# Four-layer sequence model with mixed attention, recurrence, MLP and product-key experts

A Trainium2 kernel in Tile, and a series of changes to it. Each change is traced through the code, then its result is given.

The residual `s.x` stays in SBUF as two groups of 128 tokens by 1024 columns, and four layers read it through `norm_T` and add into it. Weights stream through `ring`: `load_w` loads `raw` by DMA, ScalarE rounds it to `hi`, VectorE forms the remainder `lo`, and `mm3` runs three FP32r matmuls per product. PSUM is two pools of four one-bank tiles, `pmm` for short projections and `psm` for small results and for the four accumulators of `acc4`. `weave` interleaves generators in program order, while Tile derives the semaphores from tile accesses and frees a slot after all accessors of its tile. In `peer`, `act` holds 128 by 256 activations per partition, gated by one-hot matmuls, and its upper end serves as scratch through `arena`.

## The inputs

The reference program's inputs, by name, type and shape:

~~~text
x: float32 [1, 256, 1024]
positions: int32 [1, 256]
attn_norm_g: float32 [2, 1024]
w_in: float32 [2, 1024, 8932]
rwkv_mu: float32 [2, 1696]
rwkv_w0: float32 [2, 512]
rwkv_w2: float32 [2, 32, 512]
rwkv_a0: float32 [2, 512]
rwkv_a2: float32 [2, 32, 512]
rwkv_g2: float32 [2, 96, 512]
rwkv_k_k: float32 [2, 512]
rwkv_k_a: float32 [2, 512]
rwkv_r_k: float32 [2, 512]
rwkv_ln_g: float32 [2, 512]
rwkv_ln_b: float32 [2, 512]
pool_w: float32 [2, 4, 128, 128]
pool_scale: float32 [2, 512]
ret_gn_g: float32 [2, 512]
gate_b: float32 [2, 4, 1024]
w_branch: float32 [2, 4, 512, 1024]
w_out: float32 [2, 1024, 1024]
mlp_norm_g: float32 [2, 1024]
mlp_up: float32 [2, 1024, 4096]
mlp_down: float32 [2, 4096, 1024]
final_norm_g: float32 [1024]
c_2: float32 [1, 1024]
positions_2: int32 [1, 256]
mod_w_2: float32 [2, 1024, 6144]
mod_b_2: float32 [2, 6144]
norm_mix_2: float32 [2, 1024]
norm_ffn_2: float32 [2, 1024]
hy_w_in_2: float32 [1, 1024, 3592]
gdn_conv_2: float32 [1, 4, 1536]
gdn_a_log_2: float32 [1, 4]
gdn_dt_bias_2: float32 [1, 4]
gdn_o_norm_2: float32 [1, 128]
hy_w_out_2: float32 [1, 1024, 1024]
mla_w_in_2: float32 [1, 1024, 832]
mla_q_norm_2: float32 [1, 512]
mla_kv_norm_2: float32 [1, 256]
mla_w_uq_2: float32 [1, 512, 1536]
mla_w_ukv_2: float32 [1, 256, 2048]
mla_w_out_2: float32 [1, 1024, 1024]
peer_w_q_2: float32 [2, 1024, 2048]
peer_sub_keys_2: float32 [2, 8, 2, 128, 128]
peer_u_2: float32 [2, 16384, 1024]
peer_v_2: float32 [2, 16384, 1024]
final_norm_2: float32 [1024]
~~~

## The kernel

This version passes the check below. Parts that the changes do not touch are left out, as marked.

~~~python
import math
from contextlib import ExitStack
import numpy as np
import concourse.bacc as _bacc
import concourse.bass as bass
import concourse.tile as tile
from concourse import mybir
from concourse.bass_utils import run_bass_kernel_spmd
import concourse._compat as _compat
def _quiet(*args, **kwargs):
    pass
_compat.warn_once_per_call_stack = _quiet
_compat.log.warn_once_per_call_stack = _quiet
try:
    bass.log.warn_once_per_call_stack = _quiet
except Exception:
    pass
F = mybir.dt.float32
R = mybir.dt.float32r
I32 = mybir.dt.int32
U32 = mybir.dt.uint32
U8 = mybir.dt.uint8
AF = mybir.ActivationFunctionType
OP = mybir.AluOpType
AX = mybir.AxisListType
PSUM = bass.MemoryType.PSUM
P = 128
S = 256
D = 1024
W = 512
KAPPA = math.exp(-0.5)
MAGIC = 12582912.0
NEG = -1e30
def chunks_f(w):
    k, n = w.shape
    return w.reshape(k // P, P, n // P, P).transpose(2, 1, 0, 3)
def chunks_t(w):
    k, n = w.shape
    return w.reshape(2, 4, P, n // 256, 256).transpose(3, 0, 2, 1, 4).reshape(-1, P, 4, 256)
def chunks_r(w):
    k, n = w.shape
    return w.reshape(k // P, P, n)
def cols(v):
    return v.reshape(-1, P).T
def inv_freqs():
    f = np.float32
    a = f(500000.0) ** (-np.arange(0, 16, 2, dtype=f) / f(16))
    r = f(1.0) / (f(10000.0) ** np.linspace(0.0, 1.0, 16, dtype=f))
    b = f(10000.0) ** (-np.arange(0, 128, 2, dtype=f) / f(128))
    c = f(10000.0) ** (-np.arange(0, 64, 2, dtype=f) / f(64))
    return [x.astype(f) for x in (a, r, b, c)]
def constants():
# ... lines 53 to 78 left out
    freq = np.tile(np.concatenate(inv_freqs())[None, :], (P, 1))
    iota = np.tile(p[None, :], (P, 1))
# ... lines 81 to 83 left out
    ui = (p[None, :] >= p[:, None])
    m4 = np.stack([up, ui, up, ui], 1)
    lev = []
    for j in range(7):
        b = 1 << j
        bt, bs = p[:, None] // b, p[None, :] // b
        lev.append((bt % 2 == 1) & (bs == bt - 1))
    masks = np.concatenate([m4.reshape(P, -1), np.stack(lev, 1).reshape(P, -1)], 1).astype(np.float32)
    def flat(d):
        offs, arrs, o = {}, [], 0
        for k, v in d.items():
            v = v.reshape(P, -1)
            offs[k] = (o, v.shape[1])
            o += v.shape[1]
            arrs.append(v)
        return offs, np.ascontiguousarray(np.concatenate(arrs, 1).astype(np.float32))
    return flat(parts), flat(late), masks
(COFF, CARR), (LOFF, LARR), MARR = constants()
MERGE = (2, 3, 0, 1)
def _lay(names):
    o, out = 0, {}
    for n, w in names:
        out[n] = (o, w)
        o += w
    out["_n"] = o
    return out
# ... lines 110 to 112 left out
def pack(a):
    f = np.ascontiguousarray
    o = {}
    L = 2
# ... lines 117 to 200 left out
class K:
    def __init__(s, ctx, tc, I, O, upto):
        s.ctx, s.tc, s.nc, s.I, s.O, s.upto = ctx, tc, tc.nc, I, O, upto
        s.n = 0
        s.dbg = {}
        s.xs_alloc = s.nt_alloc = None
    def pool(s, name, bufs=1, space=None, ctx=None):
        kw = dict(space=space) if space is not None else {}
        return (ctx or s.ctx).enter_context(s.tc.tile_pool(name=name, bufs=bufs, **kw))
    def t(s, pool, shape, dt=F, tag="t", bufs=None):
        s.n += 1
        kw = dict(bufs=bufs) if bufs is not None else {}
        return pool.tile(shape, dt, tag=tag, name=f"{tag}_{s.n}", **kw)
    def mm(s, shape=(P, 512)):
        return s.t(s.pmm, list(shape), F, "mm")
    def sm(s, shape=(P, 512)):
        return s.t(s.psm, list(shape), F, "sm")
    def load_w(s, src, shape):
        nc = s.nc
        n = 1
        for k in shape:
            n *= k
        raw = s.t(s.ring, [P, 1024], F, "raw", bufs=s.RAW)[:, :n]
        hi = s.t(s.ring, [P, 1024], R, "hi", bufs=s.HI)[:, :n]
        lo = s.t(s.ring, [P, 1024], R, "lo", bufs=s.HI)[:, :n]
        nc.sync.dma_start(raw, src)
        nc.scalar.copy(hi, raw)
        nc.vector.tensor_tensor(lo, raw, hi.bitcast(F), op=OP.subtract)
        v = lambda x: x.rearrange("p (a b) -> p a b", b=shape[-1]) if len(shape) == 2 else \
            x.rearrange("p (a b c) -> p a b c", b=shape[1], c=shape[2])
        return v(hi), v(lo)
    def mm3(s, out, lh, ll, rh, rl, start, stop):
        m = s.nc.tensor.matmul
        m(out, lh, rh, start=start, stop=False)
        m(out, lh, rl, start=False, stop=False)
        m(out, ll, rh, start=False, stop=stop)
    def split(s, hi, lo, src, eng=None):
        s.nc.scalar.copy(hi, src)
        s.nc.vector.tensor_tensor(lo, src, hi.bitcast(F), op=OP.subtract)
    def rsqrt(s, out, v, n, tmp):
        nc = s.nc
        nc.scalar.activation(out, v, AF.Ln)
        nc.scalar.activation(out, out, AF.Exp, scale=-0.5)
        nc.vector.tensor_tensor(tmp, out, out, op=OP.mult)
        nc.vector.tensor_tensor(tmp, tmp, v, op=OP.mult)
        nc.vector.tensor_scalar(tmp, tmp, -0.5, 1.5, op0=OP.mult, op1=OP.add)
        nc.vector.tensor_tensor(out, out, tmp, op=OP.mult)
    def setup(s):
        nc, I = s.nc, s.I
        s.RAW, s.HI = 4, 3
        s.pst = s.pool("pst")
        s.ring = s.pool("ring")
        s.pmm = s.pool("pmm", 4, PSUM)
        s.psm = s.pool("psm", 4, PSUM)
        s.x = s.t(s.pst, [P, 2, D], F, "x")
        nc.sync.dma_start(s.x, I["x"].rearrange("(t p) d -> p t d", p=P))
        cst = s.t(s.pst, [P, CARR.shape[1]], F, "cst")
        nc.sync.dma_start(cst, I["cst"])
        s.msk = s.t(s.pst, [P, MARR.shape[1]], U8, "msk")
        for i in range(2):
            mf = s.t(s.ring, [P, 1024], F, "raw", bufs=s.RAW)[:, :704]
            nc.sync.dma_start(mf, I["msk"][:, i * 704:(i + 1) * 704])
            nc.vector.tensor_copy(s.msk[:, i * 704:(i + 1) * 704], mf)
        s.c = {k: cst[:, o:o + n] for k, (o, n) in COFF.items()}
        s.ident = s.c["ident"]
        s.sel8 = s.c["sel8"].rearrange("p (b h) -> p b h", b=4)
        s.selg = s.c["selg"].rearrange("p (b h) -> p b h", b=8)
        s.selt8 = s.c["selt8"].rearrange("p (b h) -> p b h", b=4)
        s.mask4 = s.msk[:, :512]
        s.mlev = s.msk[:, 512:].rearrange("p (l c) -> p l c", l=7)
        s.ones = s.t(s.pst, [P, 1], F, "ones")
        nc.vector.memset(s.ones, 1.0)
        s.eps = {}
        for i, v in enumerate((1e-5, 1e-6, 64e-5)):
            s.eps[v] = s.t(s.pst, [P, 1], F, f"eps{i}")
            nc.vector.memset(s.eps[v], v)
        nf = COFF["freq"][1]
        pos = s.t(s.pst, [P, 2, 2], I32, "pos")
        nc.sync.dma_start(pos, I["pos"])
        posf = s.t(s.pst, [P, 2, 2], F, "posf")
        nc.vector.tensor_copy(posf, pos)
        s.cos = s.t(s.pst, [P, 2, nf], F, "cos")
        s.sin = s.t(s.pst, [P, 2, nf], F, "sin")
        with s.tc.tile_pool(name="rope", bufs=1) as rp:
            ang = s.t(rp, [P, 2, nf], F, "ang")
            q = s.t(rp, [P, 2, nf], F, "q")
            for t in range(2):
                nc.vector.tensor_scalar(ang[:, t, :24], s.c["freq"][:, :24], posf[:, 0, t:t + 1], None, op0=OP.mult)
                nc.vector.tensor_scalar(ang[:, t, 24:], s.c["freq"][:, 24:], posf[:, 1, t:t + 1], None, op0=OP.mult)
            c1 = 6.28125
            c2 = float(np.float32(2 * math.pi - c1) // np.float32(2.0 ** -22) * 2.0 ** -22)
            c2 = round((2 * math.pi - c1) * 2 ** 17) / 2.0 ** 17
            c3 = 2 * math.pi - c1 - c2
            nc.vector.tensor_scalar(q, ang, 1.0 / (2 * math.pi), MAGIC, op0=OP.mult, op1=OP.add)
            nc.vector.tensor_scalar(q, q, MAGIC, None, op0=OP.subtract)
            for c in (c1, c2, c3):
                nc.vector.scalar_tensor_tensor(ang, q, -c, ang, op0=OP.mult, op1=OP.add)
            lim = 3.1415925
            nc.vector.tensor_scalar(q, ang, lim, -lim, op0=OP.min, op1=OP.max)
            nc.scalar.activation(s.sin, q, AF.Sin)
            nc.vector.tensor_scalar(ang, ang, math.pi / 2, None, op0=OP.add)
            nc.vector.tensor_scalar(q, ang, math.pi, -2 * math.pi, op0=OP.is_gt, op1=OP.mult)
            nc.vector.tensor_tensor(ang, ang, q, op=OP.add)
            nc.vector.tensor_scalar(q, ang, lim, -lim, op0=OP.min, op1=OP.max)
            nc.scalar.activation(s.cos, q, AF.Sin)
    def rstd(s, pool, x, eps):
        nc = s.nc
        ss = s.t(pool, [P, 2], F, "ss", bufs=2)
        tmp = s.t(pool, [P, 2], F, "rt", bufs=2)
        out = s.t(pool, [P, 2], F, "rs", bufs=2)
        for t in range(2):
            junk = s.xs_alloc() if s.xs_alloc else s.t(pool, [P, D], F, "o4", bufs=s.O4)
            nc.scalar.activation(junk, x[:, t, :], AF.Square, accum_out=ss[:, t:t + 1])
        nc.vector.tensor_scalar(ss, ss, 1.0 / D, eps, op0=OP.mult, op1=OP.add)
        s.rsqrt(out, ss, 2, tmp)
        return out
    def norm_T(s, pool, eps, scale, bias=None):
        nc = s.nc
        rs = s.rstd(pool, s.x, eps)
        hi = s.t(s.pst, [P, 8, S], R, "hT", bufs=1)
        lo = s.t(s.pst, [P, 8, S], R, "lT", bufs=1)
        xs = []
        for t in range(2):
            y = s.xs_alloc() if s.xs_alloc else s.t(pool, [P, D], F, "o4", bufs=s.O4)
            nc.vector.tensor_scalar(y, s.x[:, t, :], rs[:, t:t + 1], None, op0=OP.mult)
            xs.append(y)
        for k2 in range(4):
            ps = s.mm((P, 2, S))
            for j in range(2):
                for t in range(2):
                    k = 2 * k2 + j
                    nc.tensor.transpose(ps[:, j, t * P:(t + 1) * P], xs[t][:, k * P:(k + 1) * P], s.ident)
            for j in range(2):
                k = 2 * k2 + j
                if bias is None:
                    nc.scalar.activation(hi[:, k, :], ps[:, j, :], AF.Copy, scale=scale[:, k:k + 1])
                    nc.vector.scalar_tensor_tensor(lo[:, k, :], ps[:, j, :], scale[:, k:k + 1],
                                                   hi[:, k, :].bitcast(F), op0=OP.mult, op1=OP.subtract)
                else:
                    y = s.nt_alloc() if s.nt_alloc else s.t(pool, [P, S], F, "nt", bufs=2)
                    nc.vector.tensor_scalar(y, ps[:, j, :], scale[:, k:k + 1], bias[:, k:k + 1],
                                            op0=OP.mult, op1=OP.add)
                    s.split(hi[:, k, :], lo[:, k, :], y)
        return hi, lo
    def proj_f(s, out, w, h):
        for k in range(8):
            s.mm3(out, w[0][:, k, :], w[1][:, k, :], h[0][:, k, :], h[1][:, k, :], k == 0, k == 7)
    def proj_t(s, out, w, h, t):
        for k in range(8):
            a, b = w[k // 4]
            sl = slice(t * P, (t + 1) * P)
            s.mm3(out, h[0][:, k, sl], h[1][:, k, sl], a[:, k % 4, :], b[:, k % 4, :], k == 0, k == 7)
    def block1(s):
        nc, I = s.nc, s.I
        with ExitStack() as ctx:
            s.b1 = s.pool("b1", ctx=ctx)
            late = s.t(s.b1, [P, LARR.shape[1]], F, "late")
            nc.sync.dma_start(late, I["cst1"])
            s.l = {k: late[:, o:o + n] for k, (o, n) in LOFF.items()}
            for l in range(2):
                s.layer1(l)
                if s.upto == f"b1l{l}":
                    return
            s.final(s.b1, "fin1", 1e-5)
    def final(s, pool, name, eps):
        nc = s.nc
        fw = s.t(pool, [P, D], F, "o4", bufs=s.O4)
        src = s.I[name]
        nc.sync.dma_start(fw, bass.AP(tensor=src.tensor, offset=src.offset, ap=[[0, P], [1, D]]))
        rs = s.rstd(pool, s.x, eps)
        for t in range(2):
            nc.vector.scalar_tensor_tensor(s.x[:, t, :], s.x[:, t, :], rs[:, t:t + 1], fw, op0=OP.mult, op1=OP.mult)
    def pvs(s, l):
        pv = s.t(s.b1, [P, PV1["_n"]], F, "pv", bufs=2)
        s.nc.sync.dma_start(pv, s.I["pv1"][l])
        return {k: pv[:, v[0]:v[0] + v[1]] for k, v in PV1.items() if k != "_n"}
    def weave(s, *gens):
        live = [[g, w, 0.0] for g, w in gens]
        while live:
            live.sort(key=lambda e: e[2])
            e = live[0]
            try:
                next(e[0])
                e[2] += e[1]
            except StopIteration:
                live.remove(e)
    def layer1(s, l):
# ... lines 388 to 393 left out
        s.lora(v, sm)
        s.mg = s.t(b1, [P, 8, S], F, "mg", bufs=1)
        o_b = s.o_pair()
        s.weave((s.rwkv(v, sm, o_b), s.SHARE[0]), (s.others(l, v, sm), s.SHARE[1]))
        for _ in s.merge(l, v, 3, o_b):
            pass
        items = []
        for i in range(2):
            mh = s.t(b1, [P, 4, S], R, "o4", bufs=s.O4)
            ml = s.t(b1, [P, 4, S], R, "o4", bufs=s.O4)
            for k in range(0, 4, 2):
                s.split(mh[:, k:k + 2, :], ml[:, k:k + 2, :], s.mg[:, 4 * i + k:4 * i + k + 2, :])
            items += [(mh[:, k, :], ml[:, k, :], I["wo"][l][4 * i + k]) for k in range(4)]
        s.rows_out(items)
        s.mlp(l, v)
    SHARE = (1.0, 4.0)
    def others(s, l, v, sm):
        for n, f in enumerate((lambda o: s.poolb(v, sm, o), lambda o: s.ret(v, o), s.dsa)):
            o = s.o_pair()
            yield from f(o)
            yield from s.merge(l, v, n, o)
    def f_chunk(s, i):
        return s.load_w(s.wf[i].rearrange("p a b -> p (a b)"), (8, P))
    def f_pair(s, i):
        ps = s.mm((P, 2, S))
        for j in range(2):
            s.proj_f(ps[:, j, :], s.f_chunk(i + j), s.h)
        return ps
    def t_cols(s, i):
        w = [s.load_w(s.wt[2 * i + j].rearrange("p a b -> p (a b)"), (4, 256)) for j in range(2)]
        out = []
        for t in range(2):
            ps = s.mm((P, 256))
            s.proj_t(ps, w, s.h, t)
            out.append(ps)
        return out
    def acc4(s):
        return [[s.sm() for n in range(2)] for t in range(2)]
    def rows_step(s, acc, ah, al, w, start, stop):
        for t in range(2):
            for n in range(2):
                s.mm3(acc[t][n], ah[:, t * P:(t + 1) * P], al[:, t * P:(t + 1) * P],
                      w[0][:, n * 512:(n + 1) * 512], w[1][:, n * 512:(n + 1) * 512], start, stop)
    def add_acc(s, acc, g=None, pool=None):
        nc = s.nc
        for t in range(2):
            for n in range(2):
                xs = s.x[:, t, n * 512:(n + 1) * 512]
                if g is None:
                    nc.vector.tensor_tensor(xs, xs, acc[t][n], op=OP.add)
                else:
                    y = s.t(pool, [P, 512], F, "o2", bufs=s.O2)
                    nc.vector.tensor_tensor(y, acc[t][n], g[:, n * 512:(n + 1) * 512], op=OP.mult)
                    nc.gpsimd.tensor_tensor(xs, xs, y, op=OP.add)
    def rows_out(s, items, g=None, pool=None):
        acc = s.acc4()
        n = len(items)
        for i, (ah, al, src) in enumerate(items):
            w = s.load_w(src, (1, 1024))
            s.rows_step(acc, ah, al, (w[0][:, 0, :], w[1][:, 0, :]), i == 0, i == n - 1)
        s.add_acc(acc, g, pool)
    def mlp(s, l, v):
        nc, I, b1 = s.nc, s.I, s.b1
        h = s.norm_T(b1, 1e-5, v["mn"])
        acc = s.acc4()
        q = []
        def down():
            j, ah, al = q.pop(0)
            for i in range(2):
                k = 2 * j + i
                w = s.load_w(I["dn"][l][k], (1, 1024))
                s.rows_step(acc, ah[:, i, :], al[:, i, :], (w[0][:, 0, :], w[1][:, 0, :]), k == 0, k == 31)
        for j in range(16):
            ps = s.mm((P, 2, S))
            for i in range(2):
                w = s.load_w(I["up"][l][2 * j + i].rearrange("p a b -> p (a b)"), (8, P))
                s.proj_f(ps[:, i, :], w, h)
            r = s.t(b1, [P, 2, S], F, "gate", bufs=s.GATE)
            ah = s.t(b1, [P, 2, S], R, "o2", bufs=s.O2)
            al = s.t(b1, [P, 2, S], R, "sq", bufs=s.SQ)
            nc.scalar.activation(r, ps, AF.Relu)
            nc.vector.tensor_tensor(r, r, ps, op=OP.mult)
            s.split(ah, al, r)
            q.append((j, ah, al))
            if j >= 1:
                down()
        while q:
            down()
        s.add_acc(acc)
    def merge(s, l, v, n, o):
        nc, b1 = s.nc, s.b1
        oh, ol = o
        br = MERGE[n]
        for half in range(2):
            g = []
            for i in range(2 * half, 2 * half + 2):
                ps = s.f_pair(22 + n * 8 + 2 * i)
                gt = s.t(b1, [P, 2, S], F, "gate", bufs=s.GATE)
                for j in range(2):
                    b = br * 8 + 2 * i + j
                    nc.scalar.activation(gt[:, j, :], ps[:, j, :], AF.Identity, bias=v["gb"][:, b:b + 1])
                g.append(gt)
                yield
            for gt in g:
                nc.scalar.activation(gt, gt, AF.Sigmoid)
            for i, gt in zip(range(2 * half, 2 * half + 2), g):
                w = s.load_w(s.I["wb"][l][br][i].rearrange("p a b c -> p (a b c)"), (2, 4, P))
                ps = s.mm((P, 2, S))
                for j in range(2):
                    for k in range(4):
                        s.mm3(ps[:, j, :], w[0][:, j, k, :], w[1][:, j, k, :], oh[:, k, :], ol[:, k, :],
                              k == 0, k == 3)
                m = s.mg[:, 2 * i:2 * i + 2, :]
                if n == 0:
                    nc.vector.tensor_tensor(m, gt, ps, op=OP.mult)
                else:
                    nc.vector.tensor_tensor(gt, gt, ps, op=OP.mult)
                    nc.gpsimd.tensor_tensor(m, m, gt, op=OP.add)
                yield
    def o_pair(s):
        return (s.t(s.b1, [P, 4, S], R, "oh", bufs=s.OB), s.t(s.b1, [P, 4, S], R, "ol", bufs=s.OB))
    OB, O4, O2, RA, SQ, GATE, UM = 2, 5, 4, 14, 6, 3, 1
    def o4(s, shape):
        return s.t(s.b1, [P] + list(shape), F, "o4", bufs=s.O4)
    def o2(s, shape):
        return s.t(s.b1, [P] + list(shape), F, "o2", bufs=s.O2)
    def ra(s, shape=(S,)):
        return s.t(s.b1, [P] + list(shape), F, "ra", bufs=s.RA)
    def poolb(s, v, sm, o):
        nc = s.nc
        oh, ol = o
        pad = 16
        w = pad + S
        pc = s.o4((4, w))
        nc.gpsimd.memset(pc[:, :, :pad], 0.0)
        for i in range(2):
            nc.scalar.copy(pc[:, 2 * i:2 * i + 2, pad:], s.f_pair(14 + 2 * i))
            yield
        p16 = s.l["pool16"].rearrange("p (g t) -> p g t", g=4)
        y = s.o4((4, w))
        nc.gpsimd.memset(y[:, :, :pad], 0.0)
        nc.gpsimd.tensor_tensor(y[:, :, 1:], pc[:, :, 1:], pc[:, :, :w - 1], op=OP.add)
        res = s.o4((4, S))
        z = s.o4((3, w))
        for g in range(4):
            sh = 1 << (g + 1)
            nc.vector.scalar_tensor_tensor(res[:, g, 16:], y[:, g, pad + 16:], 1.0 / sh, pc[:, g, pad + 16:],
                                           op0=OP.mult, op1=OP.subtract)
            nc.vector.tensor_tensor(res[:, g, :16], y[:, g, pad:pad + 16], p16[:, g, :], op=OP.mult)
            nc.vector.tensor_tensor(res[:, g, :16], res[:, g, :16], pc[:, g, pad:pad + 16], op=OP.subtract)
            if g < 3:
                m = 3 - g
                nc.gpsimd.tensor_copy(z[:, :m, :], y[:, g + 1:, :])
                nc.gpsimd.tensor_tensor(y[:, g + 1:, sh:], z[:, :m, sh:], z[:, :m, :w - sh], op=OP.add)
            yield
        pw = sm[:, 1024:].rearrange("p (g c) -> p g c", g=4)
        for i in range(2):
            ps = s.sm((P, 2, S))
            for j in range(2):
                g = 2 * i + j
                nc.tensor.matmul(ps[:, j, :], pw[:, g, :], res[:, g, :], start=True, stop=True)
            for j in range(2):
                g = 2 * i + j
                nc.scalar.activation(oh[:, g, :], ps[:, j, :], AF.Copy, scale=v["ps"][:, g:g + 1])
                nc.vector.scalar_tensor_tensor(ol[:, g, :], ps[:, j, :], v["ps"][:, g:g + 1], oh[:, g, :].bitcast(F),
                                               op0=OP.mult, op1=OP.subtract)
            yield
# ... lines 561 to 670 left out
    def attend(s, p, H, t, vs, oh, ol, alloc, rows):
# ... lines 672 to 687 left out
        yield
    def softmax(s, pool, p, H, nk, scale=1.0):
        nc = s.nc
        mx = s.t(pool, [P, 8], F, "mx", bufs=2)
# ... lines 692 to 797 left out
    def head_sum(s, n, sq):
        ps = s.sm((2 * n, S))
        for j in range(n):
            s.nc.tensor.matmul(ps, s.sel8[:, j, :2 * n], sq[:, j, :], start=j == 0, stop=j == n - 1)
        return ps
    def head_rsqrt(s, pool, n, sq, scale, eps, floor=None):
        nc = s.nc
        ps = s.head_sum(n, sq)
# ... lines 806 to 814 left out
    def lora(s, v, sm):
        nc, b1 = s.nc, s.b1
        TT = nc.vector.tensor_tensor
        STT = nc.vector.scalar_tensor_tensor
# ... lines 819 to 839 left out
    def rwkv(s, v, sm, o):
        for b in range(4):
            yield from s.rwkv_block(b, v, sm, o)
    def rwkv_block(s, B, v, sm, o):
        nc, b1 = s.nc, s.b1
        oh, ol = o
        TT = nc.vector.tensor_tensor
        STT = nc.vector.scalar_tensor_tensor
        TS = nc.vector.tensor_scalar
        ACT = nc.scalar.activation
# ... lines 850 to 956 left out
        for c in range(2):
# ... lines 958 to 969 left out
            U = s.t(b1, [P, 2, 64], F, "rhs", bufs=4)
# ... lines 971 to 999 left out
    def tri_inverse(s, pool, nLT, box):
# ... lines 1001 to 1003 left out
        def sq(tag="sq"):
            return s.t(pool, [P, 4, P], F, tag, bufs=s.SQ)
        x = xt = None
        for lev in range(7):
# ... lines 1008 to 1020 left out
            for u in range(n):
                if lev == 0:
                    nc.tensor.transpose(ps[:, u, :], iy[:, u, :], s.ident)
                else:
                    nc.tensor.matmul(ps[:, u, :], iy[:, u, :], xt[:, u, :], start=True, stop=True)
            xtn = sq()
            nc.vector.tensor_copy(xtn[:, :n, :], ps[:, :n, :])
            x, xt = (iy if lev == 0 else (xn if lev < 6 else None)), xtn
            yield
        box.append(xt)
    def block2(s):
        nc, I = s.nc, s.I
        s.cond = s.t(s.pst, [P, 8], F, "cond")
        nc.sync.dma_start(s.cond, I["c"])
        sg = s.t(s.pst, [P, 8], F, "csg")
        nc.scalar.activation(sg, s.cond, AF.Sigmoid)
        nc.vector.tensor_tensor(s.cond, s.cond, sg, op=OP.mult)
        s.pv2, s.mod = [], []
        s.O4 = 3
        for l in range(2):
            pv = s.t(s.pst, [P, PV2["_n"]], F, f"pv2_{l}")
            nc.sync.dma_start(pv, I["pv2"][l])
            s.pv2.append({k: pv[:, v[0]:v[0] + v[1]] for k, v in PV2.items() if k != "_n"})
        for l in range(2):
            with ExitStack() as ctx:
                s.b1 = b = s.pool(f"mix{l}", ctx=ctx)
                for _ in s.modulate(l):
                    pass
                sc, sh, g = s.mod_cols(b, l, 0)
                s.h = s.norm_T(b, 1e-6, sc, sh)
                o = (s.t(b, [P, 8, S], R, "ohh", bufs=1), s.t(b, [P, 8, S], R, "oll", bufs=1))
                if l == 0:
                    s.hybrid(o)
                    src = I["hyo"]
                else:
                    s.mla(o)
                    src = I["mlo"]
                gr = s.row_of(s.t(b, [P, D], F, "o4", bufs=s.O4), g)
                s.rows_out([(o[0][:, k, :], o[1][:, k, :], src[k]) for k in range(8)], gr, b)
            if s.upto == f"b2l{l}_mix":
                return
            with ExitStack() as ctx:
                s.peer(s.pool(f"peer{l}", ctx=ctx), l)
            if s.upto == f"b2l{l}":
                return
        with ExitStack() as ctx:
            s.final(s.pool("fin", ctx=ctx), "fin2", 1e-6)
    def modulate(s, l):
        nc = s.nc
        m = s.t(s.pst, [P, 48], F, f"mod{l}")
        s.mod.append(m)
        for j in range(6):
            acc = s.t(s.b1, [P, D], F, "o4", bufs=s.O4)
            for k in range(8):
                raw = s.t(s.ring, [P, 1024], F, "raw", bufs=s.RAW)
                nc.sync.dma_start(raw, s.I["modw"][l][j][k])
                if k == 0:
                    nc.vector.tensor_scalar(acc, raw, s.cond[:, k:k + 1], None, op0=OP.mult)
                else:
                    nc.vector.scalar_tensor_tensor(acc, raw, s.cond[:, k:k + 1], acc, op0=OP.mult, op1=OP.add)
                yield
            ps = s.sm((P, 8))
            for k in range(8):
                nc.tensor.matmul(ps[:, k:k + 1], acc[:, k * P:(k + 1) * P], s.ones, start=True, stop=True)
            mb = s.pv2[l]["mb"][:, j * 8:(j + 1) * 8]
            nc.vector.tensor_tensor(m[:, j * 8:(j + 1) * 8], ps, mb, op=OP.add)
            yield
    def mod_cols(s, pool, l, half):
        m = s.mod[l]
        sh, sc, g = (m[:, (3 * half + i) * 8:(3 * half + i + 1) * 8] for i in range(3))
        y = s.t(pool, [P, 8], F, "mcol", bufs=2)
        s.nc.vector.scalar_tensor_tensor(y, sc, 1.0, s.pv2[l]["nf" if half else "nm"], op0=OP.add, op1=OP.mult)
        return y, sh, g
    def row_of(s, row, col):
        nc = s.nc
        for i in range(2):
            ps = s.mm((P, 4, P))
            for j in range(4):
                c = col[:, 4 * i + j:4 * i + j + 1]
                nc.tensor.matmul(ps[:, j, :], c.to_broadcast([P, P]), s.ident, start=True, stop=True)
            nc.scalar.copy(row[:, i * 512:(i + 1) * 512], ps.rearrange("p j c -> p (j c)"))
        return row
    def hybrid(s, o):
        s.wf, s.wt = s.I["hyf"], s.I["hyt"]
        s.weave((s.gdn(o), 1.0), (s.moba(o), 1.0))
    def gdn(s, o):
        nc, b1 = s.nc, s.b1
        TT = nc.vector.tensor_tensor
        STT = nc.vector.scalar_tensor_tensor
        TS = nc.vector.tensor_scalar
        ACT = nc.scalar.activation
        v = s.pv2[0]
        t1 = lambda tag, shape, bufs: s.t(b1, [P] + list(shape), F, tag, bufs=bufs)
        ps = s.mm((P, S))
        s.proj_f(ps, s.f_chunk(0), s.h)
        bg = s.t(b1, [64, S], F, "bg")
        ab = s.t(b1, [64, S], F, "ab")
        gc = s.t(b1, [64, S], F, "gc")
        r4 = slice(32, 36)
        ACT(bg[0:4], ps[0:4], AF.Sigmoid)
        TS(bg[r4], ps[r4], v["gd"][r4, 1:2], None, op0=OP.add)
        ACT(ab[r4], bg[r4], AF.Abs)
        ACT(ab[r4], ab[r4], AF.Exp, scale=-1.0)
        z, z2 = s.t(b1, [64, S], F, "lz"), s.t(b1, [64, S], F, "lz2")
        TS(z[r4], ab[r4], 2.0, None, op0=OP.add)
        nc.vector.reciprocal(z[r4], z[r4])
        TT(z[r4], z[r4], ab[r4], op=OP.mult)
        TT(z2[r4], z[r4], z[r4], op=OP.mult)
        TS(ab[r4], z2[r4], 2 / 17.0, 2 / 15.0, op0=OP.mult, op1=OP.add)
        for n in (13.0, 11.0, 9.0, 7.0, 5.0, 3.0, 1.0):
            TT(ab[r4], ab[r4], z2[r4], op=OP.mult)
            TS(ab[r4], ab[r4], 2 / n, None, op0=OP.add)
        TT(ab[r4], ab[r4], z[r4], op=OP.mult)
        STT(bg[r4], bg[r4], 0.0, ab[r4], op0=OP.max, op1=OP.add)
        al = s.t(b1, [64, 1], F, "al")
        ACT(al[r4], v["gd"][r4, 0:1], AF.Exp)
        TS(bg[r4], bg[r4], al[r4], -1.0, op0=OP.mult, op1=OP.mult)
        for c in range(4):
            cc = slice(c * 64, (c + 1) * 64)
            nc.vector.tensor_tensor_scan(gc[r4, cc], s.ones[r4].to_broadcast([4, 64]), bg[r4, cc], 0.0,
                                         op0=OP.mult, op1=OP.add)
        ps = s.sm((P, 2, 4))
        for c in range(2):
            nc.tensor.transpose(ps[:, c, :], gc[r4, c * P:(c + 1) * P], s.ident[r4, r4])
        gcol = t1("gcol", (2, 4), 1)
        nc.scalar.copy(gcol, ps)
        yield
        y = t1("qkv", (12, S), 1)
        for b in range(0, 12, 2):
            raw = t1("craw", (2, 3 + S), 2)
            nc.gpsimd.memset(raw[:, :, 0:3], 0.0)
            nc.scalar.copy(raw[:, :, 3:], s.f_pair(1 + b))
            for j in range(2):
                z = y[:, b + j, :]
                w = lambda i: v["cv"][:, 4 * (b + j) + i:4 * (b + j) + i + 1]
                TS(z, raw[:, j, 0:S], w(0), None, op0=OP.mult)
                for i in range(1, 4):
                    STT(z, raw[:, j, i:i + S], w(i), z, op0=OP.mult, op1=OP.add)
# ... lines 1159 to 1185 left out
        for hp in range(2):
            um = t1("um", (2, 2, 2, P), 1)
            bv = t1("bv", (2, 2, P), 1)
            kd = t1("kd", (2, P), 1)
            qd = t1("qd", (2, 2, P), 1)
            for hh in range(2):
                h = 2 * hp + hh
                q, k, vh = y[:, h, :], y[:, 4 + h, :], y[:, 8 + h, :]
                gb, bb = s.sm((P, S)), s.sm((P, S))
                nc.tensor.matmul(gb, s.ident[r4, 32 + h:33 + h].to_broadcast([4, P]), gc[r4],
                                 start=True, stop=True)
                nc.tensor.matmul(bb, s.ident[0:4, h:h + 1].to_broadcast([4, P]), bg[0:4],
                                 start=True, stop=True)
                kq = t1("kq", (2, 2, P), 2)
                ch = lambda z: z.rearrange("p (c t) -> p c t", c=2)
                STT(kq[:, :, 0, :], ch(bb), -1.0, ch(k), op0=OP.mult, op1=OP.mult)
                nc.gpsimd.tensor_copy(kq[:, :, 1, :], ch(q))
                TT(vh, vh, bb, op=OP.mult)
                gl = t1("gl", (4,), 2)
                nc.vector.tensor_copy(gl, gb[:, 63::64])
                g2 = t1("g2", (2,), 2)
                nc.vector.tensor_copy(g2, gcol[:, :, h])
                TT(g2[:64], g2[:64], gl[:64, 0::2], op=OP.subtract)
                dd = t1("dd", (2, P), 2)
                for c in range(2):
                    for z in range(2):
                        TS(dd[:, c, z * 64:(z + 1) * 64], gb[:, c * P + z * 64:c * P + (z + 1) * 64],
                           g2[:, c:c + 1] if z else gcol[:, c, h:h + 1], 0.0, op0=OP.subtract, op1=OP.min)
                ACT(dd, dd, AF.Exp)
                eg = t1("eg", (P,), 2)
                ACT(eg[:, :64], gb[:, P:P + 64], AF.Exp)
                ACT(eg[:, 64:], gb[:, P + 64:], AF.Exp, bias=gl[:, 2:3])
                wc = t1("wc", (1,), 2)
                ACT(wc, g2[:, 0:1], AF.Exp, bias=gl[:, 1:2], scale=-1.0)
                yield
                nc.gpsimd.tensor_tensor(qd[:, hh], kq[:, 1], eg[:, None, :].to_broadcast([P, 2, P]), op=OP.mult)
                ps = s.sm((P, 3, P))
                for c in range(2):
                    nc.tensor.transpose(ps[:, c, :], vh[:, c * P:(c + 1) * P], s.ident)
                nc.tensor.transpose(ps[:, 2, :], k[:, 0:P], s.ident)
                nc.scalar.copy(bv[:, hh], ps[:, 0:2, :])
                ACT(kd[:, hh, :], ps[:, 2, :], AF.Copy, scale=wc)
                ps = s.sm((P, 2, 2, P))
                m2 = s.mask4[:, 0:256].rearrange("p (z t) -> p z t", z=2)
# ... lines 1230 to 1232 left out
                for c in range(2):
                    u = um[:, hh, c]
                    TT(u, dd[:, c, :][:, None, :].to_broadcast([P, 2, P]), m2, op=OP.mult)
                    TT(u, u, ps[:, c], op=OP.mult)
                yield
# ... lines 1238 to 1287 left out
    def moba(s, o):
# ... lines 1289 to 1294 left out
        T = []
# ... lines 1296 to 1309 left out
        for t in range(2):
# ... lines 1311 to 1323 left out
            yield from s.attend1(p, 4, t, lambda b, kt: qkv[2][:, kt, b, :], o[0][:, 4:8, q], o[1][:, 4:8, q], s.o2)
    def causal(s, p, ps, nk, scale):
        nc = s.nc
        n = p.shape[1]
        if nk > P:
            nc.scalar.mul(p[:, :, :nk - P], ps[:, :, :nk - P], scale)
        nc.vector.scalar_tensor_tensor(p[:, :, nk - P:], ps[:, :, nk - P:], scale,
                                       s.c["cbd"][:, None, :].to_broadcast([P, n, P]), op0=OP.mult, op1=OP.add)
    def mla(s, o):
# ... lines 1333 to 1432 left out
        def heads(t, e):
# ... lines 1434 to 1438 left out
            for b0 in range(0, 4, per):
                ps = s.sm((P, per, nk))
                for b in range(per):
                    h = 2 * (b0 + b) + e
                    nc.tensor.matmul(ps[:, b, :], qn[:, h, q], kn[:, h, :nk], start=True, stop=False)
                    nc.tensor.matmul(ps[:, b, :], qrT[rows, h // 2, q], krT[rows, :nk], start=False, stop=True)
                s.causal(p[:, b0:b0 + per, :nk], ps, nk, scale)
            yield
            s.softmax(b1, p, 4, nk)
            yield
            yield from s.attend1(p, 4, t, lambda b, kt: val[:, kt, 2 * b + e, :], o[0][:, e:e + 7:2, q],
                                 o[1][:, e:e + 7:2, q], s.o2)
        s.weave((heads(0, 0), 1.0), (heads(0, 1), 1.0))
        s.weave((heads(1, 0), 1.0), (heads(1, 1), 1.0))
    def peer(s, pool, l):
        nc, I = s.nc, s.I
        TT = nc.vector.tensor_tensor
        TS = nc.vector.tensor_scalar
        ACT = nc.scalar.activation
        sc, sh, g = s.mod_cols(pool, l, 1)
        act = s.t(pool, [P, P, S], F, "act")
        flat = act.rearrange("p a t -> p (a t)")
        ptr = [P * S]
        def arena(shape, dt=F):
            n = 1
            for k in shape:
                n *= k
            ptr[0] -= n
            y = flat[:, ptr[0]:ptr[0] + n]
            if dt != F:
                y = y.bitcast(dt)
            if len(shape) == 2:
                y = y.rearrange("p (a b) -> p a b", b=shape[1])
            elif len(shape) == 3:
                y = y.rearrange("p (a b c) -> p a b c", b=shape[1], c=shape[2])
            return y
        s.b1 = pool
        s.xs_alloc = lambda: arena((D,))
        s.nt_alloc = lambda: arena((S,))
        top = ptr[0]
        s.h = s.norm_T(pool, 1e-6, sc, sh)
        s.xs_alloc = s.nt_alloc = None
        ptr[0] = top
        wT, i1T, i2T = (s.t(pool, [P, S], F, n) for n in ("wT", "i1T", "i2T"))
        def select():
            qT = arena((16, S))
            sc_ = arena((2, 16, P))
            s.wf = I["wq"][l]
            for b in range(0, 16, 2):
                nc.scalar.copy(qT[:, b:b + 2, :], s.f_pair(b))
                yield
            for hf in range(2):
                sk = s.t(s.ring, [P, 1024], F, "raw", bufs=s.RAW)
                nc.sync.dma_start(sk, I["sk"][l][hf].rearrange("p a b -> p (a b)"))
                for t in range(2):
                    for b0 in range(0, 8, 4):
# ... lines 1495 to 1501 left out
            for t in range(2):
# ... lines 1503 to 1557 left out
                for j, y in enumerate(outs):
                    nc.tensor.transpose(ps[:, j, :], y.rearrange("p h k -> p (h k)"), s.ident)
                for j, y in enumerate((wT, i1T, i2T)):
                    nc.scalar.copy(y[:, t * P:(t + 1) * P], ps[:, j, :])
                ptr[0] = top0
                yield
        def up():
            src = I["pu"][l]
            for b in range(0, P, 2):
                ps = s.mm((P, 2, S))
                for j in range(2):
                    w = s.load_w(src[b + j].rearrange("p a b -> p (a b)"), (8, P))
                    s.proj_f(ps[:, j, :], w, s.h)
                ACT(act[:, b:b + 2, :], ps, AF.Gelu)
                yield
        gs = select()
        for _ in range(8):
            next(gs)
        s.weave((gs, 1.0), (up(), 1.5))
        b2 = s.t(s.pst, [P, 4, 4, P], F, "hT", bufs=1)
        b1 = s.t(s.pst, [P, 4, 4, P], F, "lT", bufs=1)
        it = s.c["iota"]
        for n in range(S // 4):
            sl = slice(4 * n, 4 * n + 4)
            o2, o1 = b2[:, n % 4], b1[:, n % 4]
            TT(o2, it[:, None, :].to_broadcast([P, 4, P]), i2T[:, sl][:, :, None].to_broadcast([P, 4, P]),
               op=OP.is_equal)
            for j in range(4):
                t = 4 * n + j
                nc.gpsimd.tensor_scalar(o1[:, j, :], it, i1T[:, t:t + 1], wT[:, t:t + 1], op0=OP.is_equal, op1=OP.mult)
            ps = s.mm((P, 4, P))
            for j in range(4):
                nc.tensor.matmul(ps[:, j, :], o2[:, j, :], o1[:, j, :], start=True, stop=True)
            a = act.rearrange("p a t -> p t a")[:, sl, :]
            TT(a, a, ps, op=OP.mult)
        ah = s.t(s.pst, [P, 4, 2, S], R, "hT", bufs=1)
        al = s.t(s.pst, [P, 4, 2, S], R, "lT", bufs=1)
        acc = s.acc4()
        for b in range(0, P, 2):
            q = (b // 2) % 4
            s.split(ah[:, q], al[:, q], act[:, b:b + 2, :])
            for j in range(2):
                w = s.load_w(I["pw"][l][b + j], (1, 1024))
                s.rows_step(acc, ah[:, q, j, :], al[:, q, j, :], (w[0][:, 0, :], w[1][:, 0, :]),
                            b + j == 0, b + j == P - 1)
        gr = s.row_of(flat[:, :D], g)
        ptr[0] = 4 * D
        for t in range(2):
            for n in range(2):
                xs = s.x[:, t, n * 512:(n + 1) * 512]
                y = arena((512,))
                TT(y, acc[t][n], gr[:, n * 512:(n + 1) * 512], op=OP.mult)
                nc.gpsimd.tensor_tensor(xs, xs, y, op=OP.add)
def body(tc, I, O, upto="all"):
    with ExitStack() as ctx:
        k = K(ctx, tc, I, O, upto)
        k.setup()
        if not upto.startswith("b2") or True:
            k.block1()
        if not upto.startswith("b1"):
            k.block2()
        for t in range(2):
            tc.nc.sync.dma_start(O["out"][t * P:(t + 1) * P, :], k.x[:, t, :])
def build(upto="all", shapes=None):
    nc = _bacc.Bacc("TRN2", target_bir_lowering=False, num_devices=1)
    I = {}
    for n, a in shapes.items():
        I[n] = nc.dram_tensor(n, a.shape, mybir.dt.from_np(a.dtype), kind="ExternalInput").ap()
    O = {"out": nc.dram_tensor("out", (S, D), F, kind="ExternalOutput").ap()}
    with tile.TileContext(nc) as tc:
        body(tc, I, O, upto)
    nc.finalize()
    return nc
def kernel(**inputs):
    a = {k: np.asarray(v) for k, v in inputs.items()}
    arrays = pack(a)
    nc = build("all", arrays)
    res = run_bass_kernel_spmd(nc, [arrays], core_ids=[0])
    return res.results[0]["out"].reshape(1, S, D)
~~~

## The check

Each version is built for the chip and then run in the instruction-level simulator with its race detector on. The run must end, and the outputs must be finite and agree with the reference within bounds. A version can fail by a data race (a PSUM bank conflict among them), a semaphore race, a deadlock, NaN or inf, wrong values, a read of memory that it has not written, or a refusal by the build. The simulator fills memory that was never written with NaN and refuses most reads of bytes that still belong to an earlier tile. Tile gives a tile its slot at its first write; tiles of one tag take their slots in the order in which the code first writes them, while other ready work may be reordered; a deadlock over slots is found when the kernel is built.

## Change 1, to the kernel above

~~~diff
--- before.py
+++ after.py
@@ -88,7 +88,7 @@
         b = 1 << j
         bt, bs = p[:, None] // b, p[None, :] // b
         lev.append((bt % 2 == 1) & (bs == bt - 1))
-    masks = np.concatenate([m4.reshape(P, -1), np.stack(lev, 1).reshape(P, -1)], 1).astype(np.float32)
+    masks = np.concatenate([m4.reshape(P, -1), np.stack(lev, 1).reshape(P, -1)], 1).astype(np.uint8)
     def flat(d):
         offs, arrs, o = {}, [], 0
         for k, v in d.items():
@@ -222,9 +222,9 @@
             n *= k
         raw = s.t(s.ring, [P, 1024], F, "raw", bufs=s.RAW)[:, :n]
         hi = s.t(s.ring, [P, 1024], R, "hi", bufs=s.HI)[:, :n]
-        lo = s.t(s.ring, [P, 1024], R, "lo", bufs=s.HI)[:, :n]
         nc.sync.dma_start(raw, src)
         nc.scalar.copy(hi, raw)
+        lo = raw.bitcast(R)
         nc.vector.tensor_tensor(lo, raw, hi.bitcast(F), op=OP.subtract)
         v = lambda x: x.rearrange("p (a b) -> p a b", b=shape[-1]) if len(shape) == 2 else \
             x.rearrange("p (a b c) -> p a b c", b=shape[1], c=shape[2])
@@ -247,7 +247,7 @@
         nc.vector.tensor_tensor(out, out, tmp, op=OP.mult)
     def setup(s):
         nc, I = s.nc, s.I
-        s.RAW, s.HI = 4, 3
+        s.RAW, s.HI = 6, 4
         s.pst = s.pool("pst")
         s.ring = s.pool("ring")
         s.pmm = s.pool("pmm", 4, PSUM)
@@ -257,10 +257,7 @@
         cst = s.t(s.pst, [P, CARR.shape[1]], F, "cst")
         nc.sync.dma_start(cst, I["cst"])
         s.msk = s.t(s.pst, [P, MARR.shape[1]], U8, "msk")
-        for i in range(2):
-            mf = s.t(s.ring, [P, 1024], F, "raw", bufs=s.RAW)[:, :704]
-            nc.sync.dma_start(mf, I["msk"][:, i * 704:(i + 1) * 704])
-            nc.vector.tensor_copy(s.msk[:, i * 704:(i + 1) * 704], mf)
+        nc.sync.dma_start(s.msk, I["msk"])
         s.c = {k: cst[:, o:o + n] for k, (o, n) in COFF.items()}
         s.ident = s.c["ident"]
         s.sel8 = s.c["sel8"].rearrange("p (b h) -> p b h", b=4)
@@ -1094,7 +1091,7 @@
     def row_of(s, row, col):
         nc = s.nc
         for i in range(2):
-            ps = s.mm((P, 4, P))
+            ps = s.sm((P, 4, P))
             for j in range(4):
                 c = col[:, 4 * i + j:4 * i + j + 1]
                 nc.tensor.matmul(ps[:, j, :], c.to_broadcast([P, P]), s.ident, start=True, stop=True)
@@ -1121,23 +1118,14 @@
         TS(bg[r4], ps[r4], v["gd"][r4, 1:2], None, op0=OP.add)
         ACT(ab[r4], bg[r4], AF.Abs)
         ACT(ab[r4], ab[r4], AF.Exp, scale=-1.0)
-        z, z2 = s.t(b1, [64, S], F, "lz"), s.t(b1, [64, S], F, "lz2")
-        TS(z[r4], ab[r4], 2.0, None, op0=OP.add)
-        nc.vector.reciprocal(z[r4], z[r4])
-        TT(z[r4], z[r4], ab[r4], op=OP.mult)
-        TT(z2[r4], z[r4], z[r4], op=OP.mult)
-        TS(ab[r4], z2[r4], 2 / 17.0, 2 / 15.0, op0=OP.mult, op1=OP.add)
-        for n in (13.0, 11.0, 9.0, 7.0, 5.0, 3.0, 1.0):
-            TT(ab[r4], ab[r4], z2[r4], op=OP.mult)
-            TS(ab[r4], ab[r4], 2 / n, None, op0=OP.add)
-        TT(ab[r4], ab[r4], z[r4], op=OP.mult)
+        ACT(ab[r4], ab[r4], AF.Ln, bias=1.0)
         STT(bg[r4], bg[r4], 0.0, ab[r4], op0=OP.max, op1=OP.add)
         al = s.t(b1, [64, 1], F, "al")
         ACT(al[r4], v["gd"][r4, 0:1], AF.Exp)
         TS(bg[r4], bg[r4], al[r4], -1.0, op0=OP.mult, op1=OP.mult)
-        for c in range(4):
-            cc = slice(c * 64, (c + 1) * 64)
-            nc.vector.tensor_tensor_scan(gc[r4, cc], s.ones[r4].to_broadcast([4, 64]), bg[r4, cc], 0.0,
+        for c in range(2):
+            cc = slice(c * P, (c + 1) * P)
+            nc.vector.tensor_tensor_scan(gc[r4, cc], s.ones[r4].to_broadcast([4, P]), bg[r4, cc], 0.0,
                                          op0=OP.mult, op1=OP.add)
         ps = s.sm((P, 2, 4))
         for c in range(2):
@@ -1201,22 +1189,16 @@
                 STT(kq[:, :, 0, :], ch(bb), -1.0, ch(k), op0=OP.mult, op1=OP.mult)
                 nc.gpsimd.tensor_copy(kq[:, :, 1, :], ch(q))
                 TT(vh, vh, bb, op=OP.mult)
-                gl = t1("gl", (4,), 2)
-                nc.vector.tensor_copy(gl, gb[:, 63::64])
-                g2 = t1("g2", (2,), 2)
-                nc.vector.tensor_copy(g2, gcol[:, :, h])
-                TT(g2[:64], g2[:64], gl[:64, 0::2], op=OP.subtract)
+                gl = t1("gl", (1,), 2)
+                nc.vector.tensor_copy(gl, gb[:, P - 1:P])
                 dd = t1("dd", (2, P), 2)
                 for c in range(2):
-                    for z in range(2):
-                        TS(dd[:, c, z * 64:(z + 1) * 64], gb[:, c * P + z * 64:c * P + (z + 1) * 64],
-                           g2[:, c:c + 1] if z else gcol[:, c, h:h + 1], 0.0, op0=OP.subtract, op1=OP.min)
+                    TS(dd[:, c, :], gb[:, c * P:(c + 1) * P], gcol[:, c, h:h + 1], 0.0, op0=OP.subtract, op1=OP.min)
                 ACT(dd, dd, AF.Exp)
                 eg = t1("eg", (P,), 2)
-                ACT(eg[:, :64], gb[:, P:P + 64], AF.Exp)
-                ACT(eg[:, 64:], gb[:, P + 64:], AF.Exp, bias=gl[:, 2:3])
+                ACT(eg, gb[:, P:], AF.Exp)
                 wc = t1("wc", (1,), 2)
-                ACT(wc, g2[:, 0:1], AF.Exp, bias=gl[:, 1:2], scale=-1.0)
+                ACT(wc, gcol[:, 0, h:h + 1], AF.Exp, bias=gl, scale=-1.0)
                 yield
                 nc.gpsimd.tensor_tensor(qd[:, hh], kq[:, 1], eg[:, None, :].to_broadcast([P, 2, P]), op=OP.mult)
                 ps = s.sm((P, 3, P))
~~~

The change makes the masks uint8, writes `lo` over `raw` in `load_w`, resizes the ring, moves `row_of` to the `sm` tag, computes `gdn`'s softplus with `AF.Ln`, and scans its gates over 128 columns. Two things are to be checked: whether every `row_of` call can get a `psm` slot beside the live `acc4` tiles, and whether `raw` stays held until the last matmul reads `lo`.

`acc4` creates four `sm` tiles, and `psm` has 4 slots. In `block2`, `row_of` stands before `rows_out`, which creates its `acc4` afterwards, so no accumulator is live there. In `peer` the order is `acc = s.acc4()`, 64 trips of two `rows_step` calls each, then `gr = s.row_of(flat[:, :D], g)`.

With `ps = s.sm((P, 4, P))`, the first matmul of that `row_of` needs a fifth slot. Each accumulator's last reader is `TT(y, acc[t][n], gr[:, n * 512:(n + 1) * 512], op=OP.mult)`. It reads `gr`, which `nc.scalar.copy` in `row_of` fills from the waiting `ps`. The accumulators wait for `gr`, `gr` for `ps`, and `ps` for an accumulator's slot: a deadlock.

`lo = raw.bitcast(R)` is a view of the `raw` tile, so the matmuls on `rl` and `ll` are accessors and `raw` stays held until the last one.

Verdict: it deadlocks.

Result: the version deadlocked.

~~~text
DeadlockException: Deadlock detected!
Tile sm_3198_22746 (needed by I-22747, InstMatmult from kernel.py::1097) is waiting for a slot of tag 'sm' of pool 'psm' (bufs=4); all of that tag's slots are held by sm_2938_20438, sm_2939_20439, sm_2940_20440, sm_2941_20441.
Tile raw_3208_22790 (needed by I-22791, InstDMACopy from kernel.py::1073) is waiting for a slot of tag 'raw' of pool 'ring' (bufs=6); all of that tag's slots are held by raw_3202_22772, raw_3203_22775, raw_3204_22778, raw_3205_22781, raw_3206_22784, raw_3207_22787.
If the tiles on a line above must be live at the same time, raise bufs= for their tag or give some of them another tag.
  line 1616, in kernel: nc = build("all", arrays)
  line 1609, in build: with tile.TileContext(nc) as tc:
~~~

## Change 2, to the kernel above

This one passes the check and is taken as given; a later change starts from it.

~~~diff
--- before.py
+++ after.py
@@ -1479,7 +1479,7 @@
         s.h = s.norm_T(pool, 1e-6, sc, sh)
         s.xs_alloc = s.nt_alloc = None
         ptr[0] = top
-        wT, i1T, i2T = (s.t(pool, [P, S], F, n) for n in ("wT", "i1T", "i2T"))
+        wT, i1T, i2T, i1h = (s.t(pool, [P, S], F, n) for n in ("wT", "i1T", "i2T", "i1h"))
         def select():
             qT = arena((16, S))
             sc_ = arena((2, 16, P))
~~~

## Change 3, on top of change 2

~~~diff
--- before.py
+++ after.py
@@ -1456,8 +1456,8 @@
         TS = nc.vector.tensor_scalar
         ACT = nc.scalar.activation
         sc, sh, g = s.mod_cols(pool, l, 1)
-        act = s.t(pool, [P, P, S], F, "act")
-        flat = act.rearrange("p a t -> p (a t)")
+        av = s.t(pool, [P, P // 2, S, 2], F, "act")
+        flat = av.rearrange("p a t j -> p (a t j)")
         ptr = [P * S]
         def arena(shape, dt=F):
             n = 1
@@ -1568,7 +1568,7 @@
                 for j in range(2):
                     w = s.load_w(src[b + j].rearrange("p a b -> p (a b)"), (8, P))
                     s.proj_f(ps[:, j, :], w, s.h)
-                ACT(act[:, b:b + 2, :], ps, AF.Gelu)
+                ACT(av[:, b // 2].rearrange("p t j -> p j t"), ps, AF.Gelu)
                 yield
         gs = select()
         for _ in range(8):
@@ -1588,14 +1588,14 @@
             ps = s.mm((P, 4, P))
             for j in range(4):
                 nc.tensor.matmul(ps[:, j, :], o2[:, j, :], o1[:, j, :], start=True, stop=True)
-            a = act.rearrange("p a t -> p t a")[:, sl, :]
-            TT(a, a, ps, op=OP.mult)
+            a = av[:, :, sl, :]
+            TT(a, a, ps.rearrange("p t (b j) -> p b t j", j=2), op=OP.mult)
         ah = s.t(s.pst, [P, 4, 2, S], R, "hT", bufs=1)
         al = s.t(s.pst, [P, 4, 2, S], R, "lT", bufs=1)
         acc = s.acc4()
         for b in range(0, P, 2):
             q = (b // 2) % 4
-            s.split(ah[:, q], al[:, q], act[:, b:b + 2, :])
+            s.split(ah[:, q], al[:, q], av[:, b // 2].rearrange("p t j -> p j t"))
             for j in range(2):
                 w = s.load_w(I["pw"][l][b + j], (1, 1024))
                 s.rows_step(acc, ah[:, q, j, :], al[:, q, j, :], (w[0][:, 0, :], w[1][:, 0, :]),
~~~

The change stores `peer`'s activations as `av`, with each pair of rows interleaved per token, and adapts the Gelu write, the gating multiply and the split. Two things are to be checked: whether the views of `av` and `ps` in the gating multiply pair the same row and token, and whether each `up` write covers the same range of `flat` as before, relative to the `arena` tiles.

Gelu writes `ps[j, t]` through `av[:, b // 2].rearrange("p t j -> p j t")`, so row 2m+j of token t stands at av[m, t, j]. In the multiply, `a = av[:, :, sl, :]` is [P, 64, 4, 2], and `ps.rearrange("p t (b j) -> p b t j", j=2)` puts column 2m+j of token t at [m, t, j]: the same row and token. Its 64, 4 and 2 are three free dimensions, and the Trainium skill ("DVE: scalar operands, raw-bit mode, write accounting and state across instructions") lists the layout `s3s3d3_tt` with three 3-D patterns, room for all three. The split reads through the "p j t" view, so `ah[:, q, j, :]` is row b+j in token order, matching `I["pw"][l][b + j]`.

`flat` has 64 x 256 x 2 = 32768 floats, equal to 128 x 256. Step b of `up` covers `flat` 256b to 256b+511 under both layouts. `qT` and `sc_` take 4096 floats each from the top, 24576 to 32767, which are rows 96 to 127. No `yield` moves, so `weave` issues the same order, and each write overlaps the same `arena` bytes and waits for the same readers.

Verdict: it passes the check.

Result: the version passed the check.

## Change 4, on top of change 3

~~~diff
--- before.py
+++ after.py
@@ -303,6 +303,18 @@
             nc.vector.tensor_tensor(ang, ang, q, op=OP.add)
             nc.vector.tensor_scalar(q, ang, lim, -lim, op0=OP.min, op1=OP.max)
             nc.scalar.activation(s.cos, q, AF.Sin)
+    def setup2(s):
+        nc, I = s.nc, s.I
+        s.cond = s.t(s.pst, [P, 8], F, "cond")
+        nc.sync.dma_start(s.cond, I["c"])
+        sg = s.t(s.pst, [P, 8], F, "csg")
+        nc.scalar.activation(sg, s.cond, AF.Sigmoid)
+        nc.vector.tensor_tensor(s.cond, s.cond, sg, op=OP.mult)
+        s.pv2, s.mod = [], []
+        for l in range(2):
+            pv = s.t(s.pst, [P, PV2["_n"]], F, f"pv2_{l}")
+            nc.sync.dma_start(pv, I["pv2"][l])
+            s.pv2.append({k: pv[:, v[0]:v[0] + v[1]] for k, v in PV2.items() if k != "_n"})
     def rstd(s, pool, x, eps):
         nc = s.nc
         ss = s.t(pool, [P, 2], F, "ss", bufs=2)
@@ -405,7 +417,7 @@
                 s.split(mh[:, k:k + 2, :], ml[:, k:k + 2, :], s.mg[:, 4 * i + k:4 * i + k + 2, :])
             items += [(mh[:, k, :], ml[:, k, :], I["wo"][l][4 * i + k]) for k in range(4)]
         s.rows_out(items)
-        s.mlp(l, v)
+        s.weave((s.mlp(l, v), 1.0), (s.modulate(l), 1.1))
     SHARE = (1.0, 4.0)
     def others(s, l, v, sm):
         for n, f in enumerate((lambda o: s.poolb(v, sm, o), lambda o: s.ret(v, o), s.dsa)):
@@ -463,11 +475,13 @@
                 k = 2 * j + i
                 w = s.load_w(I["dn"][l][k], (1, 1024))
                 s.rows_step(acc, ah[:, i, :], al[:, i, :], (w[0][:, 0, :], w[1][:, 0, :]), k == 0, k == 31)
+                yield
         for j in range(16):
             ps = s.mm((P, 2, S))
             for i in range(2):
                 w = s.load_w(I["up"][l][2 * j + i].rearrange("p a b -> p (a b)"), (8, P))
                 s.proj_f(ps[:, i, :], w, h)
+                yield
             r = s.t(b1, [P, 2, S], F, "gate", bufs=s.GATE)
             ah = s.t(b1, [P, 2, S], R, "o2", bufs=s.O2)
             al = s.t(b1, [P, 2, S], R, "sq", bufs=s.SQ)
@@ -476,9 +490,9 @@
             s.split(ah, al, r)
             q.append((j, ah, al))
             if j >= 1:
-                down()
+                yield from down()
         while q:
-            down()
+            yield from down()
         s.add_acc(acc)
     def merge(s, l, v, n, o):
         nc, b1 = s.nc, s.b1
@@ -1030,22 +1044,10 @@
         box.append(xt)
     def block2(s):
         nc, I = s.nc, s.I
-        s.cond = s.t(s.pst, [P, 8], F, "cond")
-        nc.sync.dma_start(s.cond, I["c"])
-        sg = s.t(s.pst, [P, 8], F, "csg")
-        nc.scalar.activation(sg, s.cond, AF.Sigmoid)
-        nc.vector.tensor_tensor(s.cond, s.cond, sg, op=OP.mult)
-        s.pv2, s.mod = [], []
         s.O4 = 3
-        for l in range(2):
-            pv = s.t(s.pst, [P, PV2["_n"]], F, f"pv2_{l}")
-            nc.sync.dma_start(pv, I["pv2"][l])
-            s.pv2.append({k: pv[:, v[0]:v[0] + v[1]] for k, v in PV2.items() if k != "_n"})
         for l in range(2):
             with ExitStack() as ctx:
                 s.b1 = b = s.pool(f"mix{l}", ctx=ctx)
-                for _ in s.modulate(l):
-                    pass
                 sc, sh, g = s.mod_cols(b, l, 0)
                 s.h = s.norm_T(b, 1e-6, sc, sh)
                 o = (s.t(b, [P, 8, S], R, "ohh", bufs=1), s.t(b, [P, 8, S], R, "oll", bufs=1))
@@ -1069,8 +1071,9 @@
         nc = s.nc
         m = s.t(s.pst, [P, 48], F, f"mod{l}")
         s.mod.append(m)
+        both = s.t(s.b1, [P, 2, D], F, "mg", bufs=1)
         for j in range(6):
-            acc = s.t(s.b1, [P, D], F, "o4", bufs=s.O4)
+            acc = both[:, j % 2]
             for k in range(8):
                 raw = s.t(s.ring, [P, 1024], F, "raw", bufs=s.RAW)
                 nc.sync.dma_start(raw, s.I["modw"][l][j][k])
@@ -1575,16 +1578,34 @@
             next(gs)
         s.weave((gs, 1.0), (up(), 1.5))
         b2 = s.t(s.pst, [P, 4, 4, P], F, "hT", bufs=1)
-        b1 = s.t(s.pst, [P, 4, 4, P], F, "lT", bufs=1)
+        lt = s.t(s.pst, [P, 2048], F, "lT", bufs=1)
+        b1 = lt[:, :1536].rearrange("p (n t c) -> p n t c", n=3, t=4)
+        NB = 8
+        a16 = lt[:, 1536:1792].rearrange("p (n t c) -> p n t c", n=2, t=NB)
+        w8 = lt[:, 1792:1920].rearrange("p (n t c) -> p n t c", n=2, t=NB)
         it = s.c["iota"]
+        TS(i1h, i1T, 0.125, -0.4375, op0=OP.mult, op1=OP.add)
+        TS(i1h, i1h, MAGIC, MAGIC, op0=OP.add, op1=OP.subtract)
+        nc.vector.scalar_tensor_tensor(i1T, i1h, -8.0, i1T, op0=OP.mult, op1=OP.add)
+        row = lambda n, m: it[:, None, :m].to_broadcast([P, n, m])
+        col = lambda x, m: x[:, :, None].to_broadcast([P, x.shape[1], m])
         for n in range(S // 4):
             sl = slice(4 * n, 4 * n + 4)
-            o2, o1 = b2[:, n % 4], b1[:, n % 4]
-            TT(o2, it[:, None, :].to_broadcast([P, 4, P]), i2T[:, sl][:, :, None].to_broadcast([P, 4, P]),
-               op=OP.is_equal)
-            for j in range(4):
-                t = 4 * n + j
-                nc.gpsimd.tensor_scalar(o1[:, j, :], it, i1T[:, t:t + 1], wT[:, t:t + 1], op0=OP.is_equal, op1=OP.mult)
+            if 4 * n % NB == 0:
+                z = 4 * n // NB % 2
+                gs = slice(4 * n, 4 * n + NB)
+                TT(a16[:, z], row(NB, 16), col(i1h[:, gs], 16), op=OP.is_equal)
+                TT(w8[:, z], row(NB, 8), col(i1T[:, gs], 8), op=OP.is_equal)
+                TT(w8[:, z], w8[:, z], col(wT[:, gs], 8), op=OP.mult)
+            o2, o1 = b2[:, n % 4], b1[:, n % 3]
+            for j in range(3):
+                ACT(o2[:, j, :], it, AF.Abs, bias=i2T[:, 4 * n + j:4 * n + j + 1], scale=-1.0)
+            ACT(o2[:, 0:3, :], o2[:, 0:3, :], AF.Relu, bias=1.0, scale=-1.0)
+            TT(o2[:, 3:4, :], row(1, P), col(i2T[:, 4 * n + 3:4 * n + 4], P), op=OP.is_equal)
+            q = slice(4 * n % NB, 4 * n % NB + 4)
+            sh = [P, 4, 16, 8]
+            nc.gpsimd.tensor_tensor(o1.rearrange("p t (a b) -> p t a b", a=16), a16[:, z, q, :, None].to_broadcast(sh),
+                                    w8[:, z, q, None, :].to_broadcast(sh), op=OP.mult)
             ps = s.mm((P, 4, P))
             for j in range(4):
                 nc.tensor.matmul(ps[:, j, :], o2[:, j, :], o1[:, j, :], start=True, stop=True)
@@ -1612,8 +1633,8 @@
     with ExitStack() as ctx:
         k = K(ctx, tc, I, O, upto)
         k.setup()
-        if not upto.startswith("b2") or True:
-            k.block1()
+        k.setup2()
+        k.block1()
         if not upto.startswith("b1"):
             k.block2()
         for t in range(2):
~~~

The change moves `block2`'s parameter loads to `setup2`, weaves `modulate` with `mlp` inside `layer1`, accumulates it in the `mg` slot, and builds `peer`'s one-hot operands from factors. Two things are to be checked: whether `modulate`'s `s.sm` tile can get a `psm` slot while `mlp`'s `acc4` tiles are live, without stalling the shared `raw` ring, and whether `a16` times `w8` reproduces the old `o1`.

`acc4` in `mlp` holds all 4 `psm` slots, and its tiles are last read by `s.add_acc(acc)`, after chunk k == 31. Woven at 1.0 against 1.1, `modulate` asks for `ps = s.sm((P, 8))` of j = 0 once its eight `raw` tiles are used, while `mlp` is in its first chunks. Those matmuls wait for an accumulator's slot.

With `acc = both[:, j % 2]`, j = 1 fills the other half and its loads drain. At j = 2 `tensor_scalar` must overwrite half 0, which the j = 0 matmuls have yet to read. So the j = 2 tiles k = 0 to 3 stay unread and hold all 4 `raw` slots. The next `raw` is `mlp`'s load of `I["dn"]` chunk 10. Without it chunk 31 is never accumulated, `add_acc` never runs, no accumulator is freed, and the j = 0 matmuls never start: a deadlock.

At the second place, `i1h` is the index's quotient by 8 and `i1T` the remainder. `a16` times `w8` is the weight at 8 x quotient + remainder, the old `o1`.

Verdict: it deadlocks.

Result: the version deadlocked.

~~~text
DeadlockException: Deadlock detected!
Tile raw3_1427_7577 (needed by I-7578, InstMemset from kernel.py::868) is waiting for a slot of tag 'raw3' of pool 'b1' (bufs=1); all of that tag's slots are held by raw3_1292_6994.
Tile um_1494_7924 (needed by I-7925, InstMemset from kernel.py::954) is waiting for a slot of tag 'um' of pool 'b1' (bufs=1); all of that tag's slots are held by um_1359_7317.
Tile sm_998_5261 (needed by I-5262, InstMatmult from kernel.py::1087) is waiting for a slot of tag 'sm' of pool 'psm' (bufs=4); all of that tag's slots are held by sm_945_4973, sm_946_4974, sm_947_4975, sm_948_4976.
Tile raw_1073_5715 (needed by I-5718, InstDMACopy from kernel.py::226) is waiting for a slot of tag 'raw' of pool 'ring' (bufs=4); all of that tag's slots are held by raw_1050_5592, raw_1057_5620, raw_1065_5672, raw_1069_5705.
[cut]
~~~

## Change 5, on top of change 3

~~~diff
--- before.py
+++ after.py
@@ -1575,16 +1575,34 @@
             next(gs)
         s.weave((gs, 1.0), (up(), 1.5))
         b2 = s.t(s.pst, [P, 4, 4, P], F, "hT", bufs=1)
-        b1 = s.t(s.pst, [P, 4, 4, P], F, "lT", bufs=1)
+        lt = s.t(s.pst, [P, 2048], F, "lT", bufs=1)
+        b1 = lt[:, :1536].rearrange("p (n t c) -> p n t c", n=3, t=4)
+        NB = 8
+        a16 = lt[:, 1536:1792].rearrange("p (n t c) -> p n t c", n=2, t=NB)
+        w8 = lt[:, 1792:1920].rearrange("p (n t c) -> p n t c", n=2, t=NB)
         it = s.c["iota"]
+        TS(i1h, i1T, 0.125, -0.4375, op0=OP.mult, op1=OP.add)
+        TS(i1h, i1h, MAGIC, MAGIC, op0=OP.add, op1=OP.subtract)
+        nc.vector.scalar_tensor_tensor(i1T, i1h, -8.0, i1T, op0=OP.mult, op1=OP.add)
+        row = lambda n, m: it[:, None, :m].to_broadcast([P, n, m])
+        col = lambda x, m: x[:, :, None].to_broadcast([P, x.shape[1], m])
         for n in range(S // 4):
             sl = slice(4 * n, 4 * n + 4)
-            o2, o1 = b2[:, n % 4], b1[:, n % 4]
-            TT(o2, it[:, None, :].to_broadcast([P, 4, P]), i2T[:, sl][:, :, None].to_broadcast([P, 4, P]),
-               op=OP.is_equal)
-            for j in range(4):
-                t = 4 * n + j
-                nc.gpsimd.tensor_scalar(o1[:, j, :], it, i1T[:, t:t + 1], wT[:, t:t + 1], op0=OP.is_equal, op1=OP.mult)
+            if 4 * n % NB == 0:
+                z = 4 * n // NB % 2
+                gs = slice(4 * n, 4 * n + NB)
+                TT(a16[:, z], row(NB, 16), col(i1h[:, gs], 16), op=OP.is_equal)
+                TT(w8[:, z], row(NB, 8), col(i1T[:, gs], 8), op=OP.is_equal)
+                TT(w8[:, z], w8[:, z], col(wT[:, gs], 8), op=OP.mult)
+            o2, o1 = b2[:, n % 4], b1[:, n % 3]
+            for j in range(3):
+                ACT(o2[:, j, :], it, AF.Abs, bias=i2T[:, 4 * n + j:4 * n + j + 1], scale=-1.0)
+            ACT(o2[:, 0:3, :], o2[:, 0:3, :], AF.Relu, bias=1.0, scale=-1.0)
+            TT(o2[:, 3:4, :], row(1, P), col(i2T[:, 4 * n + 3:4 * n + 4], P), op=OP.is_equal)
+            q = slice(4 * n % NB, 4 * n % NB + 4)
+            sh = [P, 4, 16, 8]
+            nc.gpsimd.tensor_tensor(o1.rearrange("p t (a b) -> p t a b", a=16), a16[:, z, q, :, None].to_broadcast(sh),
+                                    w8[:, z, q, None, :].to_broadcast(sh), op=OP.mult)
             ps = s.mm((P, 4, P))
             for j in range(4):
                 nc.tensor.matmul(ps[:, j, :], o2[:, j, :], o1[:, j, :], start=True, stop=True)
~~~

The change splits `i1T` into a quotient `i1h` and a remainder by eight, builds `o1` on GpSimd from `a16` and `w8`, and builds three quarters of `o2` on ScalarE. Two things are to be checked: whether the rounding with `MAGIC` gives the exact quotient and remainder for every index, and whether each group of four tokens reads the `z` and `q` parts of `a16` and `w8` written for it.

Take i1 = 8a + r with r from 0 to 7. `TS(i1h, i1T, 0.125, -0.4375, op0=OP.mult, op1=OP.add)` gives a + r/8 - 0.4375, exact in fp32 and within 0.4375 of a. `MAGIC` is 1.5 x 2^23, where fp32 spacing is 1, so the add rounds to a and the subtract returns it; the Trainium skill ("VectorE: DVE Perf Modes") makes each ALU slice an fp32 ALU. `i1T` then becomes i1 - 8a = r. `a16` has its 1 at a, `w8` has the weight at r, and their product has it at 8a + r. In `o2`, Relu(1 - |i2 - iota|) is exactly 1 on equality and 0 otherwise.

Even n fills `z` = (n / 2) % 2 with tokens 4n to 4n+7 and reads `q` = 0:4. Odd n keeps that `z` and reads 4:8, which are tokens 4(n-1)+4 to 4(n-1)+7, its own four. The next refill of a `z` comes at n + 4 and overlaps bytes that GpSimd read, so Tile orders it after them. `b1`, `a16` and `w8` end at 1536, 1792 and 1920 of 2048 floats, disjoint.

Verdict: it passes the check.

Result: the version passed the check.
